# A change to a kernel

A Trainium2 kernel in Tile. Each change is traced through the code before it is run; then its result is given, and at the end why.

## The inputs

From the reference program:

~~~python
D_MODEL = 1024
BATCH = 1
SEQ = 256
DEPTH = 2
N_EVEN = (DEPTH + 1) // 2
N_ODD = DEPTH // 2
POOL_WINDOWS = (2, 4, 8, 16)
POOL_GROUPS = len(POOL_WINDOWS)
POOL_GROUP_DIM = D_MODEL // POOL_GROUPS
SSM_EXPAND = 2
SSM_D_INNER = SSM_EXPAND * D_MODEL
SSM_HEAD_DIM = 64
SSM_N_HEADS = SSM_D_INNER // SSM_HEAD_DIM
SSM_N_GROUPS = 8
SSM_HEADS_PER_GROUP = SSM_N_HEADS // SSM_N_GROUPS
SSM_D_STATE = 128
SSM_CONV = 4
SSM_CHUNK = 128
SSM_BC_DIM = SSM_N_GROUPS * SSM_D_STATE
SSM_CONV_DIM = SSM_D_INNER + 2 * SSM_BC_DIM
SSM_IN_DIM = SSM_D_INNER + SSM_CONV_DIM + SSM_N_HEADS
D_FF_DENSE = 2816
N_EXPERTS = 8
TOP_K = 2
D_FF_EXPERT = 3584
NORM_EPS = 1e-6
SSM_NORM_EPS = 1e-5
DT_MIN = 1e-3
DT_MAX = 1e-1
kernel_name = "hybrid_pool_ssd_moe_trunk"
_drawn_inputs = setup_inputs
def setup_inputs(seed: int = 0) -> dict:
    key = jax.random.key(seed)
    ks = jax.random.split(key, 32)
    f32 = jnp.float32
    def nrm(k, shape, fan_in):
        return jax.random.normal(k, shape, f32) * (fan_in ** -0.5)
    def gain(k, shape):
        return 1.0 + 0.1 * jax.random.normal(k, shape, f32)
    dt0 = jnp.exp(jax.random.uniform(ks[14], (N_ODD, SSM_N_HEADS), f32)
                  * (np.log(DT_MAX) - np.log(DT_MIN)) + np.log(DT_MIN))
    dt_bias = dt0 + jnp.log(-jnp.expm1(-dt0))
    return {
        "x": jax.random.normal(ks[0], (BATCH, SEQ, D_MODEL), f32),
        "pool_norm_w": gain(ks[1], (N_EVEN, D_MODEL)),
        "pool_w": nrm(ks[2], (N_EVEN, POOL_GROUPS, POOL_GROUP_DIM, POOL_GROUP_DIM), POOL_GROUP_DIM),
        "pool_scale": 0.5 + 0.05 * jax.random.normal(ks[3], (N_EVEN, D_MODEL), f32),
        "dense_norm_w": gain(ks[4], (N_EVEN, D_MODEL)),
        "dense_w_gate": nrm(ks[5], (N_EVEN, D_MODEL, D_FF_DENSE), D_MODEL),
        "dense_w_up": nrm(ks[6], (N_EVEN, D_MODEL, D_FF_DENSE), D_MODEL),
        "dense_w_down": nrm(ks[7], (N_EVEN, D_FF_DENSE, D_MODEL), D_FF_DENSE),
        "ssd_norm_w": gain(ks[8], (N_ODD, D_MODEL)),
        "ssd_w_in": nrm(ks[9], (N_ODD, D_MODEL, SSM_IN_DIM), D_MODEL),
        "ssd_conv_w": 0.5 * jax.random.normal(ks[10], (N_ODD, SSM_CONV, SSM_CONV_DIM), f32),
        "ssd_conv_b": 0.02 * jax.random.normal(ks[11], (N_ODD, SSM_CONV_DIM), f32),
        "ssd_dt_bias": dt_bias,
        "ssd_a_log": jnp.log(jax.random.uniform(ks[12], (N_ODD, SSM_N_HEADS), f32, 1.0, 16.0)),
        "ssd_d": gain(ks[13], (N_ODD, SSM_N_HEADS)),
        "ssd_gate_norm_w": gain(ks[15], (N_ODD, SSM_D_INNER)),
        "ssd_w_out": nrm(ks[16], (N_ODD, SSM_D_INNER, D_MODEL), SSM_D_INNER),
        "moe_norm_w": gain(ks[17], (N_ODD, D_MODEL)),
        "moe_w_router": nrm(ks[18], (N_ODD, D_MODEL, N_EXPERTS), D_MODEL),
        "moe_w_gate": nrm(ks[19], (N_ODD, N_EXPERTS, D_MODEL, D_FF_EXPERT), D_MODEL),
        "moe_w_up": nrm(ks[20], (N_ODD, N_EXPERTS, D_MODEL, D_FF_EXPERT), D_MODEL),
        "moe_w_down": nrm(ks[21], (N_ODD, N_EXPERTS, D_FF_EXPERT, D_MODEL), D_FF_EXPERT),
        "final_norm_w": gain(ks[22], (D_MODEL,)),
    }
def setup_inputs(seed=0):
    import zlib
    import numpy as np
    out = dict(_drawn_inputs(seed))
    spreads = {}
    factors = {}
    for name, (base, spread) in spreads.items():
        noise = np.random.default_rng([zlib.crc32(name.encode()), seed]).standard_normal(out[name].shape)
        drawn = base * np.exp(spread * noise) if base else spread * noise
        out[name] = __import__('jax').numpy.asarray(drawn.astype(out[name].dtype))
    for name, factor in factors.items():
        out[name] = (out[name] * factor).astype(out[name].dtype)
    return out
~~~

## The kernel

This version passes the check below. Parts that the changes do not touch are left out, as marked.

~~~python
from contextlib import ExitStack
import concourse.bass as bass
import concourse.tile as tile
from concourse import mybir
from concourse._compat import with_exitstack
F32 = mybir.dt.float32
F32R = mybir.dt.float32r
BF16 = mybir.dt.bfloat16
I32 = mybir.dt.int32
AF = mybir.ActivationFunctionType
ALU = mybir.AluOpType
AX = mybir.AxisListType
P = 128
D = 1024
T = 256
WINDOWS = (2, 4, 8, 16)
NFD = 11
NPAIR = 4
NE = 8
NFB = 7
NEG = -1e30
C_PN, C_GN, C_CB, C_CW, C_DTB, C_AL, C_MN, C_RT = 0, 8, 24, 56, 184, 185, 186, 194
C_ID = 258
C_IOTA, C_INV, C_TRI8 = C_ID + 128, C_ID + 256, C_ID + 320
NCOL = C_ID + 384
# ... lines 26 to 32 stand in the diff
class Stream:
    def __init__(self, nc, unit, chunks):
        self.nc, self.chunks = nc, chunks
        self.pools, self.of, self.cur, self.total, self.clock = [], {}, [], 0, 0
        self.add_pool(unit, NU)
        self.nd = self.ns = self.nu = 0
        self.raw, self.parts = {}, {}
        self.used = self.live = self.reserve = 0
        self.look = 2
        self.pool_every = 0
    def add_pool(self, pool, n):
        self.pools.append((pool, [0] * n))
        self.total += n
    def get(self, shape, dt=F32):
# ... lines 47 to 49 left out
        times.pop(0)
        t = pool.tile(shape, dt, tag="u", name="u")
        self.of[id(t)] = (t, times)
        return t
    def put(self, *tiles):
        for t in tiles:
            self.clock += 1
            self.of.pop(id(t))[1].append(self.clock)
            self.used -= 1
    def pump(self, to=1 << 30):
        while self.nd < min(len(self.chunks), to):
            if self.total - self.used <= max(0, self.look + 1 - self.live) + 1 + self.reserve:
                break
            src, scale = self.chunks[self.nd]
            t = self.get([P, src.shape[-1]])
# ... lines 65 to 67 left out
    def ahead(self, to):
        while self.ns < min(to, len(self.chunks)):
            i = self.ns
            src, scale = self.chunks[i]
            n = src.shape[-1]
            if i not in self.raw:
                self.pump(i + 1)
            raw = self.raw.pop(i)
            hi, lo = self.get([P, n], F32R), self.get([P, n], F32R)
            for p, s in enumerate(range(0, n, D)):
                c = slice(s, s + D)
                if scale is None:
                    self.nc.scalar.activation(hi[:, c], raw[:, c], AF.Copy)
                    on_pool = p == 1 and self.pool_every and i % self.pool_every == 0
                    eng = self.nc.gpsimd if on_pool else self.nc.vector
                    eng.tensor_sub(lo[:, c], raw[:, c], hi.bitcast(F32)[:, c])
                else:
                    w = scale[s // D]
                    self.nc.scalar.activation(hi[:, c], raw[:, c], AF.Copy, scale=w)
# ... lines 87 to 93 left out
    def next(self, k, look=None):
        self.ahead(self.nu + 1 + (self.look if look is None else look))
        hi, lo = self.parts.pop(self.nu)
        self.cur.append((hi, lo))
        self.nu += 1
        return (hi.rearrange("p (k f) -> p k f", k=k), lo.rearrange("p (k f) -> p k f", k=k))
    def done(self, n=1):
        for _ in range(n):
            self.put(*self.cur.pop(0))
        self.live -= n
        self.pump()
@with_exitstack
def trunk_kernel(ctx, tc, x, cols, bands, cbf, rows, dskip, poolw, dgate, dup, ddown, wdt, wxbc, wz, wout,
                 mgate, mup, mdown, out, stop=None):
    nc = tc.nc
    cst = ctx.enter_context(tc.tile_pool(name="cst", bufs=1))
    unit = ctx.enter_context(tc.tile_pool(name="unit", bufs=NU))
    qp = ctx.enter_context(tc.tile_pool(name="qp", bufs=NQ))
    sm = ctx.enter_context(tc.tile_pool(name="sm", bufs=1))
    psA = ctx.enter_context(tc.tile_pool(name="psA", bufs=4, space=bass.MemoryType.PSUM))
    psB = ctx.enter_context(tc.tile_pool(name="psB", bufs=4, space=bass.MemoryType.PSUM))
    ctx.enter_context(tc.manual_schedule())
    mm, act, dve, pool = nc.tensor.matmul, nc.scalar.activation, nc.vector, nc.gpsimd
    def pa(shape=(P, 512), dt=F32):
        return psA.tile(list(shape), dt, tag="a", name="a")
    def pb(shape=(P, 512), dt=F32):
        return psB.tile(list(shape), dt, tag="b", name="b")
    def q(shape=(P, 512), dt=F32):
        return qp.tile(list(shape), dt, tag="q", name="q")
    small_n = [0]
    def small(shape, dt=F32, bufs=1):
        small_n[0] += 1
        return sm.tile(list(shape), dt, name=f"s{small_n[0]}")
    xs = cst.tile([P, 2, D], F32, name="xs")
    col = cst.tile([P, NCOL], F32, name="col")
    cb = cst.tile([P, NBF], BF16, name="cb")
    rowp = ctx.enter_context(tc.tile_pool(name="rowp", bufs=1))
    def row(i, eng=None, pool=None):
        t = (pool or rowp).tile([P, D], F32, tag="row", name="row")
        (eng or nc.scalar).dma_start(t, bass.AP(tensor=rows.tensor, offset=rows.offset + i * D,
                                                ap=[[0, P], [1, D]]))
        return t
    core_scope = ctx.enter_context(ExitStack())
    padp = core_scope.enter_context(tc.tile_pool(name="padp", bufs=1))
    qap = core_scope.enter_context(tc.tile_pool(name="qap", bufs=NQA))
    def qa(shape=(P, 512), dt=F32):
        return qap.tile(list(shape), dt, tag="qa", name="qa")
    xv = x.rearrange("(t p) d -> p t d", p=P)
    for t in range(2):
        nc.sync.dma_start(xs[:, t], xv[:, t])
    dsk = cst.tile([P, 32], F32, name="dsk")
    chunks = [(poolw, None)]
    order = []
    for f in range(NFD):
        order += [dgate[f], dup[f]]
        if f:
            order.append(ddown[f - 1])
    order.append(ddown[NFD - 1])
    for j in range(NPAIR):
        order += [wz[2 * j], wz[2 * j + 1]] + [wdt] * (j == 0)
        order += [wxbc[8 + j], wxbc[12 + j], wxbc[2 * j], wxbc[2 * j + 1]]
    chunks += [(a, None) for a in order]
    for o in range(8):
        chunks.append((wout[o], [col[:, C_GN + 2 * o + e:C_GN + 2 * o + e + 1] for e in range(2)]))
    nbs = NE * NFB
    def gu(src, b):
        return [(src[b // NFB, b % NFB, h], None) for h in range(2)]
    chunks += gu(mgate, 0) + gu(mup, 0)
    for b in range(nbs):
# ... lines 163 to 168 stand in the diff
    iota1 = col[:, C_IOTA:C_IOTA + P]
    eps6 = cst.tile([P, 1], F32, name="eps6")
    eps5 = cst.tile([P, 1], F32, name="eps5")
    dve.memset(eps6, 1e-6)
    dve.memset(eps5, 1e-5)
    def table(f):
        act(small([P, 1]), eps6, f)
    def mean_square(src, junk, parts, h, on_act=True):
        c = slice(h * 512, (h + 1) * 512)
        if on_act:
            act(junk[:, c], src[:, c], AF.Square, accum_out=parts[:, h:h + 1])
        else:
            dve.scalar_tensor_tensor(junk[:, c], src[:, c], 1.0, src[:, c], op0=ALU.mult, op1=ALU.mult,
                                     accum_out=parts[:, h:h + 1])
    def rstd(parts):
        s1, rs = small([P, 1]), small([P, 1])
        dve.tensor_add(s1, parts[:, 0:1], parts[:, 1:2])
        act(s1, s1, AF.Sqrt, scale=1.0 / D, bias=eps6)
        dve.reciprocal(rs, s1)
        return rs
    def hilo(hi, lo, src):
        act(hi, src, AF.Copy)
        dve.tensor_sub(lo, src, hi.bitcast(F32))
    def norm(t, w, junk, add):
        parts = small([P, 2])
        for h in range(2):
            add(t, h)
            mean_square(xs[:, t], junk, parts, h)
        rs = rstd(parts)
        for h in range(2):
            c = slice(h * 512, (h + 1) * 512)
            dve.scalar_tensor_tensor(junk[:, c], xs[:, t, c], rs, w[:, c], op0=ALU.mult, op1=ALU.mult)
    def norm_T(t, junk, th, tl):
        for kk in range(2):
            ps = pb((P, 4, P))
            for k in range(4):
                nc.tensor.transpose(ps[:, k], junk[:, (4 * kk + k) * P:(4 * kk + k + 1) * P], ident)
            d = (slice(None), slice(4 * kk, 4 * kk + 4), slice(t * P, (t + 1) * P))
            hilo(th[d], tl[d], ps)
    def wst(ps, wh, wl, f, xh, xl, ks):
        n = len(ks)
        for i, k in enumerate(ks):
            c = slice(f * P, (f + 1) * P)
# ... lines 212 to 214 left out
    def rows_mm(acc, lh, ll, wh, wl, start, stop):
        for h in range(2):
            c = slice(h * 512, (h + 1) * 512)
            mm(acc[h], lh, wh[:, c], start=start, stop=False)
            mm(acc[h], lh, wl[:, c], start=False, stop=False)
        for h in range(2):
            c = slice(h * 512, (h + 1) * 512)
            mm(acc[h], ll, wh[:, c], start=False, stop=stop)
# ... lines 223 to 225 left out
    st.look, st.pool_every = 4, 1
# ... lines 227 to 237 left out
    hh, hl = U([P, 2, D], F32R), U([P, 2, D], F32R)
# ... lines 239 to 255 left out
    act(s1, s1, AF.Sqrt, scale=1.0 / D, bias=eps6)
# ... lines 257 to 287 left out
    acc = [[pa(), pa()] for t in range(2)]
# ... lines 289 to 297 left out
    def add_pool(t, h):
        s = slice(h * 512, (h + 1) * 512)
        y = q()
        dve.tensor_mul(y, acc[t][h], w_scale[:, s])
        dve.tensor_add(xs[:, t, s], xs[:, t, s], y)
# ... lines 303 to 319 left out
        ps = pb((P, 2, 256))
# ... lines 321 to 343 left out
    acc = [[pa(), pa()] for t in range(2)]
    def down(f, parts, w=None, ts=(0, 1)):
        dh, dl = w or st.next(2)
# ... lines 347 to 354 left out
    st.look, st.pool_every = 2, 0
    for f in range(NFD):
# ... lines 357 to 360 left out
        hh, hl = q((P, 2, T), F32R), q((P, 2, T), F32R)
# ... lines 362 to 388 left out
    st.reserve = 2
    last = [st.next(2, 2), st.next(2, 2)]
    for i in range(2):
        down(NFD - 2 + i, parts[NFD - 2 + i], last[i], (0,))
    if stop == "dense":
        for i in range(2):
            down(NFD - 2 + i, parts[NFD - 2 + i], last[i], (1,))
# ... lines 396 to 398 left out
        return finish(xs)
    norm(0, w_ssd, xn[:, 0], add_acc)
    down(NFD - 2, parts[NFD - 2], last[0], (1,))
    norm_T(0, xn[:, 0], thz, tlz)
    down(NFD - 1, parts[NFD - 1], last[1], (1,))
    st.done(2)
    norm(1, w_ssd, xn[:, 1], add_acc)
    st.reserve, st.look = 2, 2
    th, tl = thz, tlz
    nega = cst.tile([P, 1], F32, name="nega")
    nc.scalar.dma_start(dsk, bass.AP(tensor=dskip.tensor, offset=dskip.offset, ap=[[0, P], [1, 32]]))
    acs3 = padp.tile([96, T], BF16, name="acs3")
    tmaj = padp.tile([P, 2, P], F32, name="tmaj")
    def dt_part():
        wh, wl = st.next(8)
        dps = pb((P, T))
        wst(dps, wh, wl, 0, th, tl, range(8))
        st.done()
        act(nega, col[:, C_AL:C_AL + 1], AF.Exp)
        pool.tensor_scalar(nega, nega, -1.0, None, op0=ALU.mult)
        v, e, r, s, s2, pz, relu, acs, stk = [qa((P, T)) for _ in range(9)]
        dve.tensor_scalar(v, dps, col[:, C_DTB:C_DTB + 1], None, op0=ALU.add)
        act(e, v, AF.Abs)
        act(e, e, AF.Exp, scale=-1.0)
        act(relu, v, AF.Relu)
        odd = (17, 15, 13, 11, 9, 7, 5, 3)
        kc = small([P, 8])
        for i, k in enumerate(odd):
            pool.memset(kc[:, i:i + 1], 1.0 / k)
        pool.tensor_scalar(r, e, 2.0, None, op0=ALU.add)
        yield
        dve.reciprocal(r, r)
        pool.tensor_mul(s, e, r)
        pool.tensor_mul(s2, s, s)
        pool.tensor_mul(pz, s2, kc[:, 0:1].to_broadcast([P, T]))
        for i in range(1, 8):
            pool.tensor_add(pz, pz, kc[:, i:i + 1].to_broadcast([P, T]))
            pool.tensor_mul(pz, pz, s2)
        pool.tensor_mul(pz, pz, s)
        pool.tensor_add(pz, pz, s)
        pool.tensor_add(pz, pz, pz)
        dt = v
        pool.tensor_add(dt, pz, relu)
        da, one = e, r
        pool.tensor_mul(da, dt, nega.to_broadcast([P, T]))
        pool.memset(one, 1.0)
        yield
        yield
# ... lines 447 to 452 stand in the diff
        for c in range(2):
            l = slice(c * P, (c + 1) * P)
            act(stk[64:96, l], acs[64:96, l], AF.Exp, scale=-1.0, bias=acs[64:96, c * P + 127:c * P + 128])
# ... lines 456 to 484 stand in the diff
            wst(ps[:, c], wh, wl, c, th, tl, range(8))
        st.done()
# ... lines 487 to 492 stand in the diff
        act(r[:, 0], ps[:, 0], AF.Identity, scale=w[0][3], bias=bias[0])
        dve.tensor_scalar(r[:, 1], pad[:, 1, 4:], w[1][3], bias[1], op0=ALU.mult, op1=ALU.add)
        for k in range(3):
            for c in range(2):
                dve.scalar_tensor_tensor(r[:, c], pad[:, c, 1 + k:1 + k + T], w[c][k], r[:, c],
                                         op0=ALU.mult, op1=ALU.add)
        return r
    def z_tile(zps, t, i, wh, wl):
        l = slice(t * P, (t + 1) * P)
        for k in range(4):
            a, b = th[:, 4 * i + k, l], tl[:, 4 * i + k, l]
            mm(zps[t], a, wh[:, k], start=i == 0 and k == 0, stop=False)
            mm(zps[t], a, wl[:, k], start=False, stop=False)
            mm(zps[t], b, wh[:, k], start=False, stop=i == 1 and k == 3)
# ... lines 507 to 544 stand in the diff
                for h in range(4):
                    s = B_SEL + 4 * g + h
                    mm(ps[:, h], cb[:96, s:s + 1].to_broadcast([96, P]), acs3[:, c * P:(c + 1) * P],
                       start=False, stop=h == 3)
                w = qa((P, 4, P))
                for h in range(4):
                    act(w[:, h], ps[:, h], AF.Exp, bias=tmaj[:, c, 32 + 4 * g + h:33 + 4 * g + h])
                dve.tensor_mul(w, w, cbp[:, i, c, None, :].to_broadcast([P, 4, P]))
                W[i, c] = w
# ... lines 554 to 595 stand in the diff
    def step(n=1):
        while runs and n:
            try:
                next(runs[0])
            except StopIteration:
                runs.pop(0)
                n += 1
            n -= 1
    for j in range(NPAIR):
        zps = [pb(), pb()]
        if j == 0:
            zw = [st.next(4, 1), st.next(4, 0)]
# ... lines 608 to 610 left out
            free(xn)
# ... lines 612 to 614 left out
            st.done(2)
            dtg = dt_part()
            next(dtg)
        else:
            for i in range(2):
                wh, wl = st.next(4)
                for t in range(2):
                    z_tile(zps, t, i, wh, wl)
                st.done()
                if j == 1:
                    next(dtg, None) if i == 0 else step()
# ... lines 626 to 649 stand in the diff
    pool.tensor_mul(rtw, rtw, col[:, C_MN:C_MN + 8, None].to_broadcast([P, 8, 8]))
    lg = small([P, 2, 8])
    def add_out(t, h):
        s = slice(h * 512, (h + 1) * 512)
        dve.scalar_tensor_tensor(xs[:, t, s], acc[t][h], rgr[:, t:t + 1], xs[:, t, s], op0=ALU.mult, op1=ALU.add)
    def route_x(t, h):
        s = slice(h * 512, (h + 1) * 512)
        xw = q()
        pool.tensor_mul(xw, xs[:, t, s], w_moe[:, s])
        act(hnh[:, t, s], xw, AF.Copy)
        return lambda: dve.tensor_sub(hnl[:, t, s], xw, hnh.bitcast(F32)[:, t, s])
    def route_T(t):
        xT = [q((P, 4, P)), q((P, 4, P))]
        for kk in range(2):
            ps = pa((P, 4, P))
            for k in range(4):
                nc.tensor.transpose(ps[:, k], xs[:, t, (4 * kk + k) * P:(4 * kk + k + 1) * P], ident)
            (act(xT[kk], ps, AF.Copy) if kk else dve.tensor_copy(xT[kk], ps))
        return xT
    def route_l(t, xT):
        lps = pa((P, 8))
        for k in range(8):
            mm(lps, xT[k // 4][:, k % 4], rtw[:, k], start=k == 0, stop=k == 7)
        return lps
    def out_proj(o, w=None, ts=(0, 1)):
        wh, wl = w or st.next(2)
        yh, yl = yT[o // 4]
        for t in ts:
            l = slice(t * P, (t + 1) * P)
            for e in range(2):
                k = (2 * o + e) % 8
# ... lines 681 to 687 stand in the diff
        step(2 if o == 0 else 1)
        if o == 3:
# ... lines 690 to 696 stand in the diff
    act(rg, rg, AF.Sqrt, scale=1.0 / 2048, bias=eps5)
    dve.reciprocal(rgr, rg)
    last = [st.next(2, 2), st.next(2, 1)]
    hnh, hnl = U([P, 2, D], F32R), U([P, 2, D], F32R)
    for i in range(2):
        out_proj(6 + i, last[i], (0,))
    sq2 = [small([P, 2]) for t in range(2)]
    junk = [q(), q()]
    for h in range(2):
        add_out(0, h)
        act(junk[0], xs[:, 0, h * 512:(h + 1) * 512], AF.Square, accum_out=sq2[0][:, h:h + 1])
    out_proj(6, last[0], (1,))
    xT = route_T(0)
    lps0 = route_l(0, xT)
    out_proj(7, last[1], (1,))
# ... lines 712 to 714 left out
    for h in range(2):
        add_out(1, h)
        act(junk[1], xs[:, 1, h * 512:(h + 1) * 512], AF.Square, accum_out=sq2[1][:, h:h + 1])
    free(*yT[1])
    st.done(2)
    st.look = 2
    if stop == "ssd":
        return finish(xs)
# ... lines 723 to 725 left out
    wps = pb()
# ... lines 727 to 729 left out
    cgt, ceq = small([P, 2, 8, 8]), small([P, 2, 8, 8])
    other = lg[:, :, None, :].to_broadcast([P, 2, 8, 8])
    own = lg[:, :, :, None].to_broadcast([P, 2, 8, 8])
# ... lines 733 to 735 left out
    dve.tensor_mul(ceq, ceq, tri8[:, None].to_broadcast([P, 2, 8, 8]))
    dve.tensor_add(cgt, cgt, ceq)
    rank = small([P, 2, 8])
    dve.tensor_reduce(rank, cgt, axis=AX.X, op=ALU.add)
    sel = selb = small([P, 2, 8], BF16)
    dve.tensor_scalar(selb, rank, 1.5, None, op0=ALU.is_lt)
    pps = pb((P, 2, 8))
# ... lines 743 to 746 left out
    cps = pb((P, 8))
    mm(cps, ones, selb[:, 0], start=True, stop=False)
    mm(cps, ones, selb[:, 1], start=False, stop=True)
    pos1 = cst.tile([P, 2, 8], F32, name="pos1")
    low[0]()
    dve.tensor_mul(pos1, pps, sel)
    comb = cst.tile([P, 2, 8, 2], F32, name="comb")
    flag = cst.tile([P, 1], I32, name="flag")
    def combine():
        rs2 = [rstd(sq2[t]) for t in range(2)]
        table(AF.Exp)
        top, den, ex = small([P, 2]), small([P, 2]), small([P, 2, 8])
        for t in range(2):
            dve.tensor_scalar(lg[:, t], lg[:, t], rs2[t], None, op0=ALU.mult)
            pool.tensor_copy(comb[:, t, :, 1], rs2[t].to_broadcast([P, 8]))
        dve.tensor_reduce(top, lg, axis=AX.X, op=ALU.max)
        dve.tensor_sub(ex, lg, top[:, :, None].to_broadcast([P, 2, 8]))
        act(ex, ex, AF.Exp)
        dve.tensor_mul(ex, ex, sel)
        dve.tensor_reduce(den, ex, axis=AX.X, op=ALU.add)
        dve.reciprocal(den, den)
        dve.tensor_mul(comb[:, :, :, 0], ex, den[:, :, None].to_broadcast([P, 2, 8]))
        cmx = small([P, 1])
        dve.tensor_reduce(cmx, cps, axis=AX.X, op=ALU.max)
        dve.tensor_scalar(flag, cmx, 128.5, None, op0=ALU.is_gt)
# ... lines 772 to 787 stand in the diff
            for src, ps in ((hnh, ph), (hnl, pl)):
                for k in range(2):
                    c = slice((2 * kk + k) * P, (2 * kk + k + 1) * P)
                    for t in range(2):
                        mm(ps[:, k], src[:, t, c], Dv[:, t], start=t == 0, stop=t == 1)
# ... lines 793 to 798 stand in the diff
                mm(ps[:, e], pr.D.bitcast(F32)[:, t, e], comb[:, t, e0 + e], start=t == 0, stop=t == 1)
# ... lines 800 to 822 stand in the diff
        return yh, yl
    def gmm(ps, pr, e):
        s = slice(e * P, (e + 1) * P)
        for i in range(2):
            wh, wl = st.next(4)
            for k in range(4):
                a, b = pr.h[:, 4 * i + k, s], pr.l[:, 4 * i + k, s]
                mm(ps, a, wh[:, k], start=i == 0 and k == 0, stop=False)
                mm(ps, a, wl[:, k], start=False, stop=False)
                mm(ps, b, wh[:, k], start=False, stop=i == 1 and k == 3)
            st.done()
    pair = {}
    pr = None
    gen = gather(0, pos1)
    for _ in range(5):
        pair[0] = next(gen)
    def G(b):
        ps = pa()
        gmm(ps, pair[b // NFB // 2], b // NFB % 2)
        return ps
    def Gs(b, ps):
        e = b // NFB
        sil = q()
        act(sil, ps, AF.Silu, scale=pair[e // 2].g[:, e % 2, 1:2])
        if b == nbs - 1:
            table(AF.Sqrt)
        return sil
    def Uk(b, sil):
        e = b // NFB
        ps = pa()
        gmm(ps, pair[e // 2], e % 2)
        dve.scalar_tensor_tensor(sil, ps, pair[e // 2].g[:, e % 2, 1:2], sil, op0=ALU.mult, op1=ALU.mult)
        return sil
    def Tr(h):
        ps = pb((P, 4, P))
        for k in range(4):
            nc.tensor.transpose(ps[:, k], h[:, k * P:(k + 1) * P], ident)
# ... lines 860 to 865 stand in the diff
    h = Uk(0, Gs(0, gps))
    pend = hnext = None
    gen = None
    acc = None
    for b in range(nbs):
        e, fb = b // NFB, b % NFB
        if e % 2 == 1 and e + 1 < NE:
            st.reserve = 2 if fb <= NFB - 4 else 0
        if b + 1 < nbs:
            sil = Gs(b + 1, G(b + 1))
        hh, hl = hnext or Tr(h)
        hnext = None
        if pend is not None:
            scatter(*pend)
            pend = None
        if e % 2 == 1 and fb == NFB - 4 and e + 1 < NE:
            gen = gather(e + 1, pos1)
        if gen is not None:
            if fb == NFB - 2:
                for pair[e // 2 + 1] in gen:
                    pass
                gen = None
            else:
                pair[e // 2 + 1] = next(gen)
        if b + 1 < nbs:
            h = Uk(b + 1, sil)
            if (b + 1) % (2 * NFB) == 2 * NFB - 1:
# ... lines 893 to 911 stand in the diff
    with tc.If(more > 0):
        pos2 = small([P, 2, 8])
# ... lines 914 to 937 stand in the diff
                for k in range(4):
                    nc.tensor.transpose(ps[:, k], h[:, k * P:(k + 1) * P], ident)
# ... lines 940 to 973 stand in the diff
    f32 = np.float32
    a = {k: np.asarray(v) for k, v in inputs.items()}
    r = {}
    r["x"] = a["x"].reshape(T, D)
    inv = np.ones((4, 16), f32)
    band = np.zeros((P, 4, 272), f32)
    tt = np.arange(P)[:, None]
    for g, w in enumerate(WINDOWS):
        to = np.arange(T)[None, :]
# ... lines 983 to 986 left out
        m = ((tt <= tt.T) & (tt > tt.T - w)).astype(f32) - np.where(tt == tt.T, w, 0)
# ... lines 988 to 990 left out
    ident = np.eye(P, dtype=f32)
# ... lines 992 to 994 left out
    r["cols"] = np.concatenate([
# ... lines 996 to 1000 left out
        ident, iota1, np.broadcast_to(inv.reshape(1, 64), (P, 64)), tri8], axis=1)
    bf = mybir.dt.np(BF16) if hasattr(mybir.dt, "np") else None
    if bf is None:
# ... lines 1004 to 1009 left out
    r["cbf"] = np.concatenate([ident, negm, tri, np.ones((P, P), f32), sel], axis=1).astype(bf)
    r["rows"] = np.concatenate([a[k].reshape(1, D) for k in
# ... lines 1012 to 1016 left out
    def kd(w, n):
        return w.reshape(n, 2, P, D).transpose(0, 2, 1, 3).reshape(n, P, 2048)
# ... lines 1019 to 1021 left out
    w_in = a["ssd_w_in"].reshape(D, 6176)
# ... lines 1023 to 1033 left out
def kernel(**inputs):
# ... lines 1035 to 1040 left out
    for name in _INS:
        v = np.ascontiguousarray(arrays[name])
        feed[f"in_{name}"] = v
        args.append(nc.dram_tensor(f"in_{name}", v.shape, mybir.dt.from_np(v.dtype), kind="ExternalInput").ap())
    args.append(nc.dram_tensor("out_0", (T, D), F32, kind="ExternalOutput").ap())
# ... lines 1046 to 1049 left out
~~~

## The check

Each version is built for the chip and then run in the instruction-level simulator with its race detector on. The run must end, and the outputs must be finite and agree with the reference within bounds. A version can fail by a data race, a semaphore race, a deadlock, NaN or inf, wrong values, a read of memory that it has not written, or a refusal by the build. The simulator fills memory that was never written with NaN and refuses most reads of bytes that still belong to an earlier tile. Tile gives a tile its slot at its first write; tiles of one tag take their slots in the order in which the code first writes them, while other ready work may be reordered; a deadlock over slots is found when the kernel is built.

## Change 1, to the kernel above

~~~diff
--- before.py
+++ after.py
@@ -26,7 +26,7 @@
 B_ID, B_NEG, B_TRI, B_ONE, B_SEL = 0, 128, 256, 384, 512
 NBF = 544
 NU = 17
-NQ = 13
+NQ = 12
 NQA = 15
 NU2 = 5
 NWARM = 16
@@ -163,6 +163,7 @@
         if b + 1 < nbs:
             chunks += gu(mgate, b + 1) + gu(mup, b + 1)
         chunks += gu(mdown, b)
+    chunks.append(chunks.pop(-3))
     st = Stream(nc, unit, chunks)
     U, free = st.get, st.put
     ident = col[:, C_ID:C_ID + P]
@@ -447,6 +448,14 @@
         for c in range(2):
             l = slice(c * P, (c + 1) * P)
             dve.tensor_tensor_scan(acs[:, l], one[:, l], da[:, l], 0.0, ALU.mult, ALU.add)
+        a1, a2 = qa((P, T), BF16), qa((P, T), BF16)
+        dve.tensor_copy(a1, acs)
+        pool.tensor_sub(s, acs, a1)
+        dve.tensor_copy(acs3[0:32], a1[0:32])
+        dve.tensor_copy(a2, s)
+        pool.tensor_sub(s2, s, a2)
+        dve.tensor_copy(acs3[32:64], a2[32:64])
+        dve.tensor_copy(acs3[64:96], s2[64:96])
         yield
         dve.tensor_copy(stk[0:32], dt[0:32])
         dve.tensor_scalar(stk[32:64], acs[32:64], -1.0, None, op0=ALU.mult)
@@ -456,29 +465,19 @@
         dve.tensor_mul(stk[64:96], stk[64:96], dt[64:96])
         act(stk[96:128], acs[96:128], AF.Exp)
         yield
-        a1, a2 = qa((P, T), BF16), qa((P, T), BF16)
-        dve.tensor_copy(a1, acs)
-        pool.tensor_sub(s, acs, a1)
-        dve.tensor_copy(acs3[0:32], a1[0:32])
-        dve.tensor_copy(a2, s)
-        pool.tensor_sub(s2, s, a2)
-        dve.tensor_copy(acs3[32:64], a2[32:64])
-        dve.tensor_copy(acs3[64:96], s2[64:96])
         ps = pa((P, 2, P))
         for c in range(2):
             nc.tensor.transpose(ps[:, c], stk[:, c * P:(c + 1) * P], ident)
         act(tmaj, ps, AF.Copy)
         yield
-    def hb(what, c, g):
-        o = what * 32 + 4 * g
-        if c is None:
-            return tmaj[:, :, o:o + 4, None].to_broadcast([P, 2, 4, 64])
-        return tmaj[:, c, o:o + 4, None].to_broadcast([P, 4, 64])
+    def hb(what, c, j):
+        o = what * 32 + 8 * j
+        return tmaj[:, c, o:o + 8, None].to_broadcast([P, 8, 64])
     pads = [padp.tile([P, 2, T + 4], F32, name=f"pad{i}") for i in range(2)]
     for p_ in pads:
         pool.memset(p_[:, :, 0:4], 0.0)
     npad = [0]
-    def xbc_chunk(ct0):
+    def xbc_chunk(ct0, mid):
         wh, wl = st.next(8)
         ps = pb((P, 2, T))
         for c in range(2):
@@ -487,6 +486,7 @@
         pad = pads[npad[0] % 2]
         npad[0] += 1
         act(pad[:, :, 4:], ps, AF.Copy)
+        mid()
         r = q((P, 2, T))
         w = [[col[:, C_CW + 4 * (ct0 + c) + k:C_CW + 4 * (ct0 + c) + k + 1] for k in range(4)] for c in range(2)]
         bias = [col[:, C_CB + ct0 + c:C_CB + ct0 + c + 1] for c in range(2)]
@@ -507,38 +507,38 @@
     yT = {}
     ssq = cst.tile([P, 2, NPAIR], F32, name="ssq")
     def core(j, B, C, X, sz):
-        gs = (2 * j, 2 * j + 1)
-        xdt, xd, xde, xts = [], [], [], []
         bps = pa((P, 2, P))
         for i in range(2):
             nc.tensor.transpose(bps[:, i], B[:, i, 0:P], ident)
         bt = qa((P, 2, P))
         act(bt, bps, AF.Copy)
-        for i, g in enumerate(gs):
+        xt = []
+        for c in range(2):
             ps = pa((P, 2, 2, P))
-            for c in range(2):
+            for i in range(2):
                 for s in range(2):
-                    nc.tensor.transpose(ps[:, c, s], X[i][:, s, c * P:(c + 1) * P], ident)
-            xt = qa((P, 2, 4, 64))
-            act(xt.rearrange("p c h d -> p (c h d)"), ps.rearrange("p c s d -> p (c s d)"), AF.Copy)
-            xts.append(xt)
+                    nc.tensor.transpose(ps[:, i, s], X[i][:, s, c * P:(c + 1) * P], ident)
+            xt.append(qa((P, 8, 64)))
+            act(xt[c].rearrange("p h d -> p (h d)"), ps.rearrange("p i s d -> p (i s d)"), AF.Copy)
         cbp = pa((P, 2, 2, P))
         for i in range(2):
             for c in range(2):
                 l = slice(c * P, (c + 1) * P)
                 mm(cbp[:, i, c], B[:, i, l], C[:, i, l], start=True, stop=True)
         yield
-        for xt, g in zip(xts, gs):
-            a, b, e = qa((P, 2, 4, 64)), qa((P, 2, 4, 64)), qa((P, 4, 64))
-            pool.tensor_mul(a, xt, hb(0, None, g))
-            pool.tensor_mul(e, xt[:, 0], hb(2, 0, g))
-            pool.tensor_mul(b, xt, dsk[:, None, 4 * g:4 * g + 4, None].to_broadcast([P, 2, 4, 64]))
-            xdt.append(a)
-            xd.append(b)
-            xde.append(e)
+        xdt, xd = [], []
+        for c in range(2):
+            xdt.append(qa((P, 8, 64)))
+            pool.tensor_mul(xdt[c], xt[c], hb(0, c, j))
+        xde = qa((P, 8, 64))
+        pool.tensor_mul(xde, xt[0], hb(2, 0, j))
+        for c in range(2):
+            xd.append(qa((P, 8, 64)))
+            pool.tensor_mul(xd[c], xt[c], dsk[:, 8 * j:8 * j + 8, None].to_broadcast([P, 8, 64]))
         W = {}
         for c in range(2):
-            for i, g in enumerate(gs):
+            for i in range(2):
+                g = 2 * j + i
                 ps = pa((P, 4, P))
                 mm(ps, cb[:, B_ID:B_ID + P], cb[:, None, B_NEG:B_NEG + P].to_broadcast([P, 4, P]),
                    start=True, stop=False)
@@ -554,42 +554,39 @@
             yield
         sps = pa((P, 2, 256))
         for i in range(2):
-            mm(sps[:, i], bt[:, i], xde[i].rearrange("p h d -> p (h d)"), start=True, stop=True)
+            mm(sps[:, i], bt[:, i], xde[:, 4 * i:4 * i + 4].rearrange("p h d -> p (h d)"), start=True, stop=True)
         S = qa((P, 2, 256))
         act(S, sps, AF.Copy)
-        y = [None, None]
-        yps = pa((P, 2, 4, 64))
+        def diag(c):
+            yps = pa((P, 8, 64))
+            for h in range(8):
+                mm(yps[:, h], W[h // 4, c][:, h % 4], xdt[c][:, h], start=True, stop=True)
+            return yps
+        def gated(c, eng):
+            yf = xd[c].rearrange("p h d -> p (h d)")
+            eng.tensor_mul(yf, yf, sz[c])
+            act(sz[c], yf, AF.Square, accum_out=ssq[:, c, j:j + 1])
+        yps = diag(0)
+        dve.tensor_add(xd[0], xd[0], yps)
+        gated(0, pool)
+        yield
+        ops = pa((P, 8, 64))
         for i in range(2):
-            for h in range(4):
-                mm(yps[:, i, h], W[i, 0][:, h], xdt[i][:, 0, h], start=True, stop=True)
-        y[0] = qa((P, 2, 4, 64))
-        for i in range(2):
-            dve.tensor_add(y[0][:, i], xd[i][:, 0], yps[:, i])
-        yield
-        ops = pa((P, 2, 4, 64))
-        for i in range(2):
-            mm(ops[:, i].rearrange("p h d -> p (h d)"), C[:, i, P:], S[:, i], start=True, stop=True)
-        y[1] = qa((P, 2, 4, 64))
-        for i, g in enumerate(gs):
-            dve.tensor_mul(y[1][:, i], ops[:, i], hb(3, 1, g))
-        yps = pa((P, 2, 4, 64))
-        for i in range(2):
-            for h in range(4):
-                mm(yps[:, i, h], W[i, 1][:, h], xdt[i][:, 1, h], start=True, stop=True)
-        for i in range(2):
-            pool.tensor_add(y[1][:, i], y[1][:, i], xd[i][:, 1])
-            dve.tensor_add(y[1][:, i], y[1][:, i], yps[:, i])
+            mm(ops[:, 4 * i:4 * i + 4].rearrange("p h d -> p (h d)"), C[:, i, P:], S[:, i], start=True, stop=True)
+        yo = qa((P, 8, 64))
+        dve.tensor_mul(yo, ops, hb(3, 1, j))
+        pool.tensor_add(xd[1], xd[1], yo)
+        yps = diag(1)
+        dve.tensor_add(xd[1], xd[1], yps)
+        gated(1, dve)
         yield
         if j % 2 == 0:
             yT[j // 2] = (U([P, 8, T], F32R), U([P, 8, T], F32R))
         yh, yl = yT[j // 2]
         for t in range(2):
-            yf = y[t].rearrange("p i h d -> p (i h d)")
-            pool.tensor_mul(yf, yf, sz[t])
-            act(sz[t], yf, AF.Square, accum_out=ssq[:, t, j:j + 1])
             ps = pa((P, 4, P))
             for k in range(4):
-                nc.tensor.transpose(ps[:, k], yf[:, k * P:(k + 1) * P], ident)
+                nc.tensor.transpose(ps[:, k], xd[t].rearrange("p h d -> p (h d)")[:, k * P:(k + 1) * P], ident)
             d = (slice(None), slice(4 * (j % 2), 4 * (j % 2) + 4), slice(t * P, (t + 1) * P))
             hilo(yh[d], yl[d], ps)
     runs = []
@@ -626,24 +623,21 @@
                     st.pool_every = 2
                 else:
                     step()
-        B = xbc_chunk(16 + 2 * j)
-        if j < 2:
-            next(dtg, None)
-        step()
-        C = xbc_chunk(24 + 2 * j)
+        def mid():
+            if j < 2:
+                next(dtg, None)
+            step()
+        B = xbc_chunk(16 + 2 * j, mid)
+        C = xbc_chunk(24 + 2 * j, step)
         sz = [q(), q()]
         for t in range(2):
             act(sz[t], zps[t], AF.Silu)
         act(B, B, AF.Silu)
         act(C, C, AF.Silu)
-        step()
         X = []
         for i in range(2):
-            X.append(xbc_chunk(4 * j + 2 * i))
+            X.append(xbc_chunk(4 * j + 2 * i, mid if j == 0 else step))
             act(X[i], X[i], AF.Silu)
-            if j == 0:
-                next(dtg, None)
-            step()
         runs.append(core(j, B, C, X, sz))
     free(th, tl)
     rtw = col[:, C_RT:C_RT + 64].rearrange("p (k e) -> p k e", k=8)
@@ -681,7 +675,7 @@
                 rows_mm(acc[t], yh[:, k, l], yl[:, k, l], wh[:, e], wl[:, e], o == 0 and e == 0, o == 7 and e == 1)
         if w is None:
             st.done()
-    st.reserve, st.look, st.pool_every = 2, 3, 3
+    st.reserve, st.look, st.pool_every = 2, 2, 3
     acc = [[pb(), pb()] for t in range(2)]
     for o in range(6):
         out_proj(o)
@@ -690,7 +684,10 @@
             free(*yT[0])
     step(9)
     core_scope.close()
-    st.add_pool(ctx.enter_context(tc.tile_pool(name="unit2", bufs=NU2)), NU2)
+    unit2 = ctx.enter_context(tc.tile_pool(name="unit2", bufs=NU2))
+    st.add_pool(unit2, NU2)
+    def U2(shape, dt=F32):
+        return unit2.tile(shape, dt, tag="u", name="u")
     table(AF.Sqrt)
     rg, rgr = small([P, 2]), small([P, 2])
     dve.tensor_reduce(rg, ssq, axis=AX.X, op=ALU.add)
@@ -772,16 +769,15 @@
     w_fin = row(4)
     class Pair:
         pass
-    def gather(e0, pos):
+    def gather(e0, pos, alloc=U):
         pr = Pair()
         pr.D = q((P, 2, 2, P), F32R)
         dve.tensor_tensor(pr.D, iota1[:, None, None, :].to_broadcast([P, 2, 2, P]),
                           pos[:, :, e0:e0 + 2, None].to_broadcast([P, 2, 2, P]), op=ALU.is_equal)
-        pr.h, pr.l = U([P, 8, T], F32R), U([P, 8, T], F32R)
+        pr.h, pr.l = alloc([P, 8, T], F32R), alloc([P, 8, T], F32R)
         Dv = pr.D.rearrange("p t e s -> p t (e s)")
         if e0 == 0 and pos is pos1:
             low[1]()
-            combine()
         yield pr
         for kk in range(4):
             ph, pl = pa((P, 2, T)), pb((P, 2, T))
@@ -793,6 +789,8 @@
             act(pr.h[:, 2 * kk:2 * kk + 2], ph, AF.Copy)
             dve.tensor_copy(pr.l[:, 2 * kk:2 * kk + 2], pl)
             yield pr
+        if e0 == 0 and pos is pos1:
+            combine()
         ps = pb((P, 2, 2))
         for e in range(2):
             for t in range(2):
@@ -800,23 +798,26 @@
         pr.g = small([P, 2, 2])
         dve.tensor_copy(pr.g, ps)
         yield pr
-    def transposed_slots(pr, e):
+    def transposed_slots(pr, e, tag="dt", bufs=2):
         ps = pb((P, 2, P))
         for t in range(2):
             nc.tensor.transpose(ps[:, t], pr.D.bitcast(F32)[:, t, e], ident)
-        dt = q((P, 2, P), F32R)
+        dt = sm.tile([P, 2, P], F32R, tag=tag, name=tag, bufs=bufs)
         act(dt, ps, AF.Copy)
         return dt
+    def scatter_part(dt, yh, yl, t, h):
+        ps = pa() if h else pb()
+        mm(ps, dt[:, t], yh[h], start=True, stop=False)
+        mm(ps, dt[:, t], yl[h], start=False, stop=True)
+        s = slice(h * 512, (h + 1) * 512)
+        dve.tensor_add(xs[:, t, s], xs[:, t, s], ps)
     def scatter(dt, yh, yl):
         for t in range(2):
             for h in range(2):
-                ps = pa() if h else pb()
-                mm(ps, dt[:, t], yh[h], start=True, stop=False)
-                mm(ps, dt[:, t], yl[h], start=False, stop=True)
-                s = slice(h * 512, (h + 1) * 512)
-                dve.tensor_add(xs[:, t, s], xs[:, t, s], ps)
-    def gate_out(acc, g):
-        yh, yl = [q(dt=F32R), q(dt=F32R)], [q(dt=F32R), q(dt=F32R)]
+                scatter_part(dt, yh, yl, t, h)
+    def gate_out(acc, g, y=None):
+        y = y or [q(dt=F32R) for _ in range(4)]
+        yh, yl = y[:2], y[2:]
         for h in range(2):
             act(yh[h], acc[h], AF.Copy, scale=g)
             dve.scalar_tensor_tensor(yl[h], acc[h], g, yh[h].bitcast(F32), op0=ALU.mult, op1=ALU.subtract)
@@ -860,6 +861,14 @@
         hh, hl = q((P, 4, P), F32R), q((P, 4, P), F32R)
         hilo(hh, hl, ps)
         return hh, hl
+    def D_half(b, i, acc, hh, hl):
+        dh, dl = st.next(2)
+        last = (b, i) == (nbs - 2, 1)
+        for k in range(2):
+            kk = 2 * i + k
+            rows_mm(acc, hh[:, kk], hl[:, kk], dh[:, k], dl[:, k], b % NFB == 0 and kk == 0,
+                    last and k == 1 if b >= nbs - 2 else b % NFB == NFB - 1 and kk == 3)
+        st.done()
     st.reserve = 0
     gps = G(0)
     next(gen)
@@ -893,19 +902,21 @@
                 free(pair[e // 2].h, pair[e // 2].l)
         if fb == 0:
             acc = [pb(), pb()]
+        pr = pair[e // 2]
+        if fb == NFB - 1:
+            dt = transposed_slots(pr, e % 2)
         for i in range(2):
             if b == nbs - 2 and i == 1:
-                hnext = Tr(h)
-            dh, dl = st.next(2)
-            for k in range(2):
-                kk = 2 * i + k
-                rows_mm(acc, hh[:, kk], hl[:, kk], dh[:, k], dl[:, k], fb == 0 and kk == 0, fb == NFB - 1 and kk == 3)
-            st.done()
-        if fb == NFB - 1:
-            pr = pair[e // 2]
-            dt = transposed_slots(pr, e % 2)
+                break
+            D_half(b, i, acc, hh, hl)
+        if b == nbs - 2:
+            held = (b, 1, acc, hh, hl)
+            hnext = Tr(h)
+        if fb == NFB - 1 and b < nbs - 1:
             pend = (dt,) + gate_out(acc, pr.g[:, e % 2, 0:1])
-    scatter(*pend)
+    D_half(*held)
+    yu = unit.tile([P, 4, 512], F32R, tag="u", name="u")
+    yh, yl = gate_out(acc, pr.g[:, 1, 0:1], [yu[:, i] for i in range(4)])
     assert st.nu == len(chunks)
     more = nc.values_load(flag[0:1, 0:1], min_val=0, max_val=1,
                           skip_runtime_bounds_check_because="a comparison's result")
@@ -914,24 +925,23 @@
         dve.tensor_scalar(pos2, pos1, -128.0, None, op0=ALU.add)
         for e in range(NE):
             if e % 2 == 0:
-                for pr in gather(e, pos2):
+                for pr2 in gather(e, pos2, U2):
                     pass
             s = slice((e % 2) * P, (e % 2) * P + P)
-            acc = [pb(), pb()]
+            acc2 = [pa(), pa()]
             for fb in range(NFB):
                 pss = []
                 for src in (mgate, mup):
                     ps = pa()
                     for i in range(2):
-                        w = U([P, 4, 512])
+                        w = U2([P, 4, 512])
                         nc.sync.dma_start(w.rearrange("p k f -> p (k f)"), src[e, fb, i])
                         for k in range(4):
                             kk = 4 * i + k
-                            mm(ps, pr.h.bitcast(F32)[:, kk, s], w[:, k], start=kk == 0, stop=False)
-                            mm(ps, pr.l.bitcast(F32)[:, kk, s], w[:, k], start=False, stop=kk == 7)
-                        free(w)
+                            mm(ps, pr2.h.bitcast(F32)[:, kk, s], w[:, k], start=kk == 0, stop=False)
+                            mm(ps, pr2.l.bitcast(F32)[:, kk, s], w[:, k], start=False, stop=kk == 7)
                     pss.append(ps)
-                h, g = q(), pr.g[:, e % 2, 1:2]
+                h, g = q(), pr2.g[:, e % 2, 1:2]
                 act(h, pss[0], AF.Silu, scale=g)
                 dve.scalar_tensor_tensor(h, pss[1], g, h, op0=ALU.mult, op1=ALU.mult)
                 ps = pb((P, 4, P))
@@ -940,34 +950,35 @@
                 hT = q((P, 4, P))
                 act(hT, ps, AF.Copy)
                 for i in range(2):
-                    w = U([P, 2, D])
+                    w = U2([P, 2, D])
                     nc.sync.dma_start(w.rearrange("p k f -> p (k f)"), mdown[e, fb, i])
                     for k in range(2):
                         kk = 2 * i + k
                         for hf in range(2):
-                            mm(acc[hf], hT[:, kk], w[:, k, hf * 512:(hf + 1) * 512],
+                            mm(acc2[hf], hT[:, kk], w[:, k, hf * 512:(hf + 1) * 512],
                                start=fb == 0 and kk == 0, stop=fb == NFB - 1 and kk == 3)
-                    free(w)
-            dt = transposed_slots(pr, e % 2)
-            scatter(dt, *gate_out(acc, pr.g[:, e % 2, 0:1]))
-            if e % 2:
-                free(pr.h, pr.l)
+            dt2 = transposed_slots(pr2, e % 2, "dt2", 1)
+            scatter(dt2, *gate_out(acc2, pr2.g[:, e % 2, 0:1]))
+    table(AF.Sqrt)
     ov = out.rearrange("(t p) d -> p t d", p=P)
     o = U([P, 2, D])
     jk = U([P, 2, D])
-    sq, sd, rs = [[small([P, 1]) for t in range(2)] for _ in range(3)]
-    table(AF.Sqrt)
-    dve.scalar_tensor_tensor(jk[:, 0], xs[:, 0], 1.0, xs[:, 0], op0=ALU.mult, op1=ALU.mult, accum_out=sq[0])
-    pool.tensor_mul(o[:, 1], xs[:, 1], w_fin)
-    act(jk[:, 1], xs[:, 1], AF.Square, accum_out=sq[1])
+    sq = [small([P, 2]) for t in range(2)]
     for t in range(2):
-        act(sd[t], sq[t], AF.Sqrt, scale=1.0 / D, bias=eps6)
-        dve.reciprocal(rs[t], sd[t])
-        if t == 0:
-            dve.scalar_tensor_tensor(o[:, 0], xs[:, 0], rs[0], w_fin, op0=ALU.mult, op1=ALU.mult)
-        else:
-            act(o[:, 1], o[:, 1], AF.Copy, scale=rs[1])
-        nc.sync.dma_start(ov[:, t], o[:, t])
+        for h in range(2):
+            scatter_part(dt, yh, yl, t, h)
+            mean_square(xs[:, t], jk[:, t], sq[t], h)
+        if t:
+            pool.tensor_mul(o[:, 1], xs[:, 1], w_fin)
+    rs = [rstd(sq[t]) for t in range(2)]
+    for t in range(2):
+        for h in range(2):
+            s = slice(h * 512, (h + 1) * 512)
+            if t == 0:
+                dve.scalar_tensor_tensor(o[:, 0, s], xs[:, 0, s], rs[0], w_fin[:, s], op0=ALU.mult, op1=ALU.mult)
+            else:
+                act(o[:, 1, s], o[:, 1, s], AF.Copy, scale=rs[1])
+            nc.sync.dma_start(ov[:, t, s], o[:, t, s])
 def _columns(v, n):
     return v.reshape(n, P).T
 def layout(np, inputs):
~~~

### Trace

1. The hunks, in order.
- `NQ` 13→12: one slot fewer for tag "q".
- `chunks.append(chunks.pop(-3))`: the order of the last weight chunks.
- The `acs3` split moves two yields earlier in `dt_part`; `hb` takes 8 heads by `j`.
- `xbc_chunk` gains `mid()` between the pad copy and `r = q(...)`.
- `core`: tiles `xt`, `xdt`, `xd` are per chunk c with 8 heads; new `diag`, `gated`, `yo`; tags "qa" and "a".
- The j loop passes `mid` or `step`; `st.look` 3→2 for `out_proj`.
- `U2` allocates from `unit2` (5 slots) outside the Stream; `gather` takes `alloc`; `combine()` moves after the kk loop.
- `transposed_slots` uses `sm` tags "dt" (2 bufs) and "dt2" (1); `scatter_part`; `gate_out(y)`; `D_half` with a new stop flag.
- Expert loop: `held`, `yu`; the last scatter moves behind the `If`.
- `If` body: `pr2`, `acc2 = [pa(), pa()]`, `U2`, `dt2`. Final norm by halves.

2. SBUF. One q slot of 2048 B per partition goes; "dt" and "dt2" add 3 × 1024 B. Net growth is about 1 KiB. The total cannot be formed from the printed lines.

3. Chunk order. For b = 55 only `mdown` is appended. The tail was g55, u55, d54h0, d54h1, d55h0, d55h1. `pop(-3)` takes d54h1 and puts it last. Consumption: b = 54 runs `G(55)`, `Uk(55)`, `D_half(54, 0)`, then `break`; b = 55 runs halves 0 and 1; `D_half(*held)` runs (54, 1). The two orders agree. In the stop flag, `last and k == 1 if b >= nbs - 2 else ...` sets stop only on the held half at k = 1. Start stays at b = 49, kk = 0. `acc` in `held` is the pair made at fb = 0 of e = 7, so the group is one start, one stop.

4. `dt_part`. The moved block reads `acs`, written by the scan just above, and overwrites `s`, `s2`, last read by `pool.tensor_add(pz, pz, s)` and the `pz` loop. Two-input ops `pool.tensor_sub(s, acs, a1)` start at partition 0 on both sides. Calls to `next(dtg)`: first call (yield 1), `mid` of B0 (yield 2), `step` for C0, `mid` of X0 twice (yield 3, then scan and split to yield 4), j = 1 i = 0 (`stk`, yield 5). At j = 1 i = 1 `step()` runs segment 1 of `core(0)`, which reads no `tmaj`. `mid` of B1 writes `tmaj`, then `step()` runs the segment with `hb(0, c, j)`. The write precedes the first read.

5. `core` indices. `ps[:, i, s]` flattens to (i s d) = 512 columns, heads 4i+2s and 4i+2s+1, so `xt[c]` is heads 8j..8j+7, matching `o = what * 32 + 8 * j` and `dsk[:, 8 * j:8 * j + 8]`. `W[h // 4, c][:, h % 4]` picks group i and head h%4. `xde[:, 4 * i:4 * i + 4]` gives 256 columns for `sps[:, i]`. `dve.tensor_add(xd[0], xd[0], yps)` has one PSUM input; the `pool` ops `tensor_add(xd[1], xd[1], yo)` and `gated(0, pool)` touch SBUF only. Tag "qa" live at most: bt, xt×2, xdt×2, xde, xd×2, W×4, S, yo = 14 of 15, fewer once `xt` is released. Tag "a": `cbp` plus one rotating tile.

6. Tag "q" in the SSD loop. Pair j holds B, C, sz×2, X×2. While pair j+1 allocates its six, B and X of j are released after segment 1, and `sz[0]` after `gated(0)`. The peak stays below 12.

7. `combine()`. In `gather(0, pos1)` five `next` calls end after kk = 3. `next(gen)` after `gps = G(0)` runs `combine()`, then the matmul on `comb`, then `pr.g`, before `Gs(0, gps)` reads `g`. `cps` (tag "b") stays live until `combine`; with `pps`, `wps` and one `pl` that is at most 4.

8. End of the expert loop. Live "q" at b = 55: hh/hl of 54, hh/hl of 55, `pr.D` until `transposed_slots`; 5 of 12. `dt` of e = 7 takes a "dt" slot; the one of e = 6 was scattered at b = 49. `yu` takes a "u" slot of `unit` after all weights are done. `gate_out` writes `yu[:, 0..3]` and releases `acc`, so both PSUM pools are free before the `If`.

9. `If` body, tag "u" of `unit2`: `pr2.h`, `pr2.l` plus rotating `w`, 5 slots. At e = 2 the new pair is first written after the last read of the old one (gate/up matmuls of e = 1, fb = 6). No cycle here.

10. `If` body, tag "a", `psA` with `bufs=4`. `acc2` moved from `pb` to `pa`. Slots are given at first write.
- fb = 0: gate `ps` (slot 1), up `ps` (slot 2). `act(h, pss[0], ...)` and the `scalar_tensor_tensor` on `pss[1]` release both. `acc2[0]`, `acc2[1]` are first written by `mm(acc2[hf], ...)` and take two slots.
- fb = 1..6: `acc2` holds 2; gate and up take the other 2. Does any wait on a fifth? The gate tile needs a slot freed by reads of the previous fb, which depend only on earlier matmuls. The transpose tile is `pb((P, 4, P))`. Count: 4 of 4.
- After fb = 6: `transposed_slots` uses `pb`; `gate_out(acc2, ...)` reads both accumulators into four q tiles; `scatter_part` takes `pa()` for h = 1 with gate and up slots free.
- Next even e: `gather` takes `ph = pa`, one at a time, with `acc2` released.
The first-write order matches the order of use on PE, so no cycle forms. If slots rotated strictly by `tile()` order, the up tile of fb = 1 could land on `acc2`; the stated rule is a slot from the free pool at first write, which the count satisfies.

11. Across the `If`. `dt`, `yu` and `w_fin` are written before it and read after it. The body uses "dt2", `unit2` and "q", so it asks for neither slot. `xs` additions commute; the last expert's first 128 tokens are added later. `combine` is skipped for `pos2` by `pos is pos1`. Stream tiles in `unit2` were all put by `st.done()` and the `free(pair...)` at b = 54; where `hnh`, `hnl` sit is decided in lines 47 to 49, left out. If both sit in `unit2`, they are read by every gather: 2 + 2 for `pr2` leaves 1 slot for `w`, which serialises but still advances.

12. Final norm. `scatter_part(dt, yh, yl, t, h)` adds into `xs[:, t, s]`, then `mean_square` reads that half and writes `sq[t][:, h]`. Both columns are written before `rstd`. `pool.tensor_mul(o[:, 1], xs[:, 1], w_fin)` follows both halves of t = 1. Four DMAs cover `ov` in disjoint halves, each after its writer. `o` and `jk` come from `U`, whose count omits `yu`; `unit` has 17 slots with few live.

13. Weighing. No fault is certain. Possible ones: a slot deadlock at build from the full `psA` in the `If`, from uncounted `U2` tiles, or from `st.look` with the Stream count; then SBUF space by 1 KiB. The riskiest new access is `acc2 = [pa(), pa()]` beside the gate and up tiles, closed by the 4-of-4 count and `ps = pb((P, 4, P))`. The version is expected to pass.

Verdict before the run: it passes the check (chance of passing: 66 in 100).

### Result

The version passed the check.

## Why change 1 passed

A near version deadlocked:

~~~text
DeadlockException: Deadlock detected!
Tile u_12504 (needed by I-12498, BassTileConditionalBlock from kernel.py::921) is waiting for a slot of tag 'u' (without tag= or offset=, a tile's tag is its name) of pool 'unit' (bufs=17); only 3 of that tag's slots are held (by u_12486, u_4363, u_4364), but this control-flow block can't start until as many are free as its body uses.
If the tiles on a line above must be live at the same time, raise bufs= for their tag or give some of them another tag.
  line 1059, in kernel: with tile.TileContext(nc) as tc:
~~~

From that version to this one (the hunks that bear on the fault; 7 others are left out):

~~~diff
--- before.py
+++ after.py
@@ -687,5 +685,8 @@
     step(9)
     core_scope.close()
-    st.add_pool(ctx.enter_context(tc.tile_pool(name="unit2", bufs=NU2)), NU2)
+    unit2 = ctx.enter_context(tc.tile_pool(name="unit2", bufs=NU2))
+    st.add_pool(unit2, NU2)
+    def U2(shape, dt=F32):
+        return unit2.tile(shape, dt, tag="u", name="u")
     table(AF.Sqrt)
     rg, rgr = small([P, 2]), small([P, 2])
@@ -769,14 +770,13 @@
     class Pair:
         pass
-    def gather(e0, pos):
+    def gather(e0, pos, alloc=U):
         pr = Pair()
         pr.D = q((P, 2, 2, P), F32R)
         dve.tensor_tensor(pr.D, iota1[:, None, None, :].to_broadcast([P, 2, 2, P]),
                           pos[:, :, e0:e0 + 2, None].to_broadcast([P, 2, 2, P]), op=ALU.is_equal)
-        pr.h, pr.l = U([P, 8, T], F32R), U([P, 8, T], F32R)
+        pr.h, pr.l = alloc([P, 8, T], F32R), alloc([P, 8, T], F32R)
         Dv = pr.D.rearrange("p t e s -> p t (e s)")
         if e0 == 0 and pos is pos1:
             low[1]()
-            combine()
         yield pr
         for kk in range(4):
@@ -797,9 +799,9 @@
         dve.tensor_copy(pr.g, ps)
         yield pr
-    def transposed_slots(pr, e):
+    def transposed_slots(pr, e, tag="dt", bufs=2):
         ps = pb((P, 2, P))
         for t in range(2):
             nc.tensor.transpose(ps[:, t], pr.D.bitcast(F32)[:, t, e], ident)
-        dt = sm.tile([P, 2, P], F32R, tag="dt", name="dt", bufs=2)
+        dt = sm.tile([P, 2, P], F32R, tag=tag, name=tag, bufs=bufs)
         act(dt, ps, AF.Copy)
         return dt
@@ -914,5 +916,5 @@
             pend = (dt,) + gate_out(acc, pr.g[:, e % 2, 0:1])
     D_half(*held)
-    yu = U([P, 4, 512], F32R)
+    yu = unit.tile([P, 4, 512], F32R, tag="u", name="u")
     yh, yl = gate_out(acc, pr.g[:, 1, 0:1], [yu[:, i] for i in range(4)])
     assert st.nu == len(chunks)
@@ -924,5 +926,5 @@
         for e in range(NE):
             if e % 2 == 0:
-                for pr2 in gather(e, pos2):
+                for pr2 in gather(e, pos2, U2):
                     pass
             s = slice((e % 2) * P, (e % 2) * P + P)
@@ -933,5 +935,5 @@
                     ps = pa()
                     for i in range(2):
-                        w = U([P, 4, 512])
+                        w = U2([P, 4, 512])
                         nc.sync.dma_start(w.rearrange("p k f -> p (k f)"), src[e, fb, i])
                         for k in range(4):
@@ -950,5 +951,5 @@
                 act(hT, ps, AF.Copy)
                 for i in range(2):
-                    w = U([P, 2, D])
+                    w = U2([P, 2, D])
                     nc.sync.dma_start(w.rearrange("p k f -> p (k f)"), mdown[e, fb, i])
                     for k in range(2):
@@ -957,9 +958,6 @@
                             mm(acc2[hf], hT[:, kk], w[:, k, hf * 512:(hf + 1) * 512],
                                start=fb == 0 and kk == 0, stop=fb == NFB - 1 and kk == 3)
-                    free(w)
-            dt2 = transposed_slots(pr2, e % 2)
+            dt2 = transposed_slots(pr2, e % 2, "dt2", 1)
             scatter(dt2, *gate_out(acc2, pr2.g[:, e % 2, 0:1]))
-            if e % 2:
-                free(pr2.h, pr2.l)
     table(AF.Sqrt)
     ov = out.rearrange("(t p) d -> p t d", p=P)
~~~

The place most open to a break is the entry to `tc.If(more > 0)`. The change moves the last scatter behind the block, so `yu` and `dt` are written before it and read after it.

The deciding rule comes from the message: the block "can't start until as many are free as its body uses".

In the near version the body took its 336 `w` tiles and 8 gather tiles through `U`, which draws on the pools `unit` and `unit2`, both in the Stream by then. Three of the 17 slots of `unit` were held, which left 14, and by the message that was fewer than the body uses there. The message gives only ids. `u_4363` and `u_4364` are likely `hnh` and `hnl`, and `u_12486` is likely `yu = U([P, 4, 512], F32R)`. The readers of `yu` stand after the block, so its slot could not come free first.

Here `yu = unit.tile(...)` stays in `unit`, while `gather(e, pos2, U2)` and both `w = U2(...)` lines draw only on `unit2`. The body asks `unit` for nothing. The tag `"dt2"` separates the body from the held `dt` in the same way; no run with a shared tag and `U2` is shown.

The original kernel also called `U` in the body. There `scatter(*pend)` ran before the block, so no `yu` crossed it, which likely protected it.

On a chip. No chip run of this version is shown, and a pass in the simulator leaves that open.

The trace in hindsight. By the entry rule, held slots of a pool and tag that the body uses can keep the block from starting at all. Step 11 decided it: the body uses `"dt2"` and `unit2` and asks for neither held slot. It did not state the entry rule of the block, and step 13 ranked `acc2` as the riskiest access, while the near run points to `yu` held across the `If`. Step 11's case of `hnh`, `hnl` in `unit2` was a guess on left-out lines; the message likely places them in `unit`. Steps 2 and 7 also rested on left-out lines, and step 6 gave its peak without a count. The pass settles, for the build and the simulator, the SBUF space, the 4-of-4 count in `psA`, the uncounted `U2` tiles and `st.look`.

To carry over. When a change leaves a tile written before a `tc.If` and read after it, list the pools and tags that the body allocates from and check that the held tile's pool and tag together are not among them (here both pools use the tag "u"), or that enough slots stay free at entry.
